# A change to a kernel

A Trainium2 kernel in Tile. Each change is traced through the code before it is run; then its result is given, and at the end why.

## The inputs

From the reference program:

~~~python
D_MODEL = 1024
BATCH = 1
SEQ = 256
DEPTH = 2
HEAD_DIM = 64
A_HEADS = 4
MOBA_BLOCK = 256
MOBA_TOPK = 3
MOBA_Q_CHUNK = 128
B_HEADS = 8
B_KV_HEADS = 2
WINDOW = 128
C_HEADS = 4
SB_Q_BLOCK = 128
MEM_LEN = 256
X_HEADS = 4
X_HEAD_DIM = 128
D_FF = 2816
N_EXPERTS = 8
TOP_K = 2
D_FF_EXPERT = 3584
ROPE_THETA = 10000.0
EPS = 1e-6
N_BRANCH = 3
A_W = A_HEADS * HEAD_DIM
B_QW = B_HEADS * HEAD_DIM
B_KVW = B_KV_HEADS * HEAD_DIM
C_W = C_HEADS * HEAD_DIM
X_W = X_HEADS * X_HEAD_DIM
IN_W = 3 * A_W + B_QW + 2 * B_KVW + 3 * C_W + N_BRANCH * D_MODEL
N_DENSE = (DEPTH + 1) // 2
N_MOE = DEPTH // 2
kernel_name = "hybrid_moba_swa_stickbreak_gated_moe"
F32 = jnp.float32
_drawn_inputs = setup_inputs
def setup_inputs(seed: int = 0) -> dict:
    key = jax.random.key(seed)
    ks = jax.random.split(key, 24)
    def w(k, shape, fan_in):
        return jax.random.normal(k, shape, F32) * (fan_in ** -0.5)
    def gain(k, shape):
        return 1.0 + 0.02 * jax.random.normal(k, shape, F32)
    return {
        "x": jax.random.normal(ks[0], (BATCH, SEQ, D_MODEL), F32),
        "mem": jax.random.normal(ks[1], (BATCH, MEM_LEN, D_MODEL), F32),
        "norm_mix": gain(ks[2], (DEPTH, D_MODEL)),
        "w_in": w(ks[3], (DEPTH, D_MODEL, IN_W), D_MODEL),
        "w_proj_a": w(ks[4], (DEPTH, A_W, D_MODEL), A_W),
        "w_proj_b": w(ks[5], (DEPTH, B_QW, D_MODEL), B_QW),
        "w_proj_c": w(ks[6], (DEPTH, C_W, D_MODEL), C_W),
        "w_mix_out": w(ks[7], (DEPTH, D_MODEL, D_MODEL), D_MODEL),
        "sinks": 0.5 * jax.random.normal(ks[8], (DEPTH, B_HEADS), F32),
        "norm_cross": gain(ks[9], (DEPTH, D_MODEL)),
        "norm_mem": gain(ks[10], (DEPTH, D_MODEL)),
        "w_xq": w(ks[11], (DEPTH, D_MODEL, X_W), D_MODEL),
        "w_xkv": w(ks[12], (DEPTH, D_MODEL, 2 * X_W), D_MODEL),
        "w_xo": w(ks[13], (DEPTH, X_W, D_MODEL), X_W),
        "norm_ffn": gain(ks[14], (DEPTH, D_MODEL)),
        "ffn_gate": w(ks[15], (N_DENSE, D_MODEL, D_FF), D_MODEL),
        "ffn_up": w(ks[16], (N_DENSE, D_MODEL, D_FF), D_MODEL),
        "ffn_down": w(ks[17], (N_DENSE, D_FF, D_MODEL), D_FF),
        "moe_router": w(ks[18], (N_MOE, D_MODEL, N_EXPERTS), D_MODEL),
        "moe_gate": w(ks[19], (N_MOE, N_EXPERTS, D_MODEL, D_FF_EXPERT), D_MODEL),
        "moe_up": w(ks[20], (N_MOE, N_EXPERTS, D_MODEL, D_FF_EXPERT), D_MODEL),
        "moe_down": w(ks[21], (N_MOE, N_EXPERTS, D_FF_EXPERT, D_MODEL), D_FF_EXPERT),
        "final_norm": gain(ks[22], (D_MODEL,)),
    }
def setup_inputs(seed=0):
    import zlib
    import numpy as np
    out = dict(_drawn_inputs(seed))
    spreads = {}
    factors = {'sinks': 4.112,
     'norm_cross': 4.447,
     'norm_mem': 2.782,
     'final_norm': 7.996,
     'norm_ffn': 2.719}
    for name, (base, spread) in spreads.items():
        noise = np.random.default_rng([zlib.crc32(name.encode()), seed]).standard_normal(out[name].shape)
        drawn = base * np.exp(spread * noise) if base else spread * noise
        out[name] = jnp.asarray(drawn.astype(out[name].dtype))
    for name, factor in factors.items():
        out[name] = (out[name] * factor).astype(out[name].dtype)
    return out
~~~

## The kernel

This version passes the check below. Parts that the changes do not touch are left out, as marked.

~~~python
import math
from contextlib import ExitStack
import concourse.bass as bass
import concourse.tile as tile
from concourse import mybir
from concourse.masks import make_identity
from concourse._compat import with_exitstack
F32 = mybir.dt.float32
F32R = mybir.dt.float32r
I32 = mybir.dt.int32
BF16 = mybir.dt.bfloat16
AF = mybir.ActivationFunctionType
ALU = mybir.AluOpType
AX = mybir.AxisListType
PSUM = bass.MemoryType.PSUM
P = 128
D = 1024
KC = D // P
S = 256
NT = S // P
D_FF = 2816
N_EXP = 8
D_FFE = 3584
FG = 512
EPS = 1e-6
NEG = -1e30
FAR = 1000.0
TB = 32
# ... lines 29 to 36 stand in the diff
    def __init__(self, tc, ctx):
        self.moe_phase = False
        self.tc = tc
        self.nc = tc.nc
        self.ctx = ctx
        self.const = ctx.enter_context(tc.tile_pool(name="const", bufs=1))
        self.rawp = ctx.enter_context(tc.tile_pool(name="rawp", bufs=RAW1))
        self.raws = [self.rawp] * RAW1
        self.early = {}
        self.g0 = 56
        self.gate(None, None, 0)
    def raw_tile(self):
        pool = self.raws.pop(0)
        self.raws.append(pool)
        return pool.tile([P, 2048], F32, tag="raw", name="raw")
    def split(self, raw):
# ... lines 53 to 55 left out
        a = nc.scalar.activation(wh, raw, AF.Copy)
        self.nsplit += 1
        b = nc.vector.tensor_tensor(wl, raw, wh.bitcast(F32), op=ALU.subtract)
# ... lines 59 to 62 left out
    def behind(self, i, ref):
        if ref is not None:
            self.tc.add_manual_dep(i.ins, ref.ins.name, mybir.DependencyInfo(
                mybir.DependencyClass.NoSync, mybir.DependencyReason.DATA), reason="order")
# ... lines 67 to 69 left out
        raw = self.raw_tile()[:, :1024]
        fill(raw.rearrange("p (a b) -> p a b", a=a))
        return tuple(w.rearrange("p (a b) -> p a b", a=a) for w in self.split(raw))
    def load_rows(self, w2d, k0, nk, c0, ncol, pieces=1):
        if self.early:
            key = (w2d.tensor.name, w2d.offset, k0, c0)
            if key in self.early:
                return self.early.pop(key)
        raw = self.raw_tile()
        self.load(raw, w2d, k0, nk, c0, ncol, pieces)
        return raw
    def load_early(self, raw, w2d, k0, nk, c0, ncol, pieces=1):
        self.load(raw, w2d, k0, nk, c0, ncol, pieces)
        self.early[w2d.tensor.name, w2d.offset, k0, c0] = raw
    def load(self, raw, w2d, k0, nk, c0, ncol, pieces):
        n = nk // pieces
        for i in range(0, nk, n):
            self.nc.sync.dma_start(
                raw.rearrange("p (k f) -> p k f", k=nk)[:, i:i + n, :],
                w2d[(k0 + i) * P:(k0 + i + n) * P, c0:c0 + ncol].rearrange("(k p) f -> p k f", p=P))
    def split_rows(self, w2d, k0, nk, c0, ncol, pieces=1):
        raw = self.load_rows(w2d, k0, nk, c0, ncol, pieces)
# ... lines 92 to 107 left out
    def unit(self, w2d, c0, hT, transposed, name):
        hH, hL = hT
        halves = self.split_rows(w2d, 0, KC, c0, 256)
        ps = self.mm_tile(name).rearrange("p (a b) -> p a b", a=2)
        for i in range(2):
            s = slice(i * P, (i + 1) * P)
            for k in range(KC):
                wh, wl = halves[k // 4]
                kk = k % 4
                if transposed:
                    self.mm3(ps[:, i, :], wh[:, kk, s], wl[:, kk, s], hH[:, k, :], hL[:, k, :],
                             k == 0, k == KC - 1)
                else:
                    self.mm3(ps[:, i, :], hH[:, k, s], hL[:, k, s], wh[:, kk, :], wl[:, kk, :],
                             k == 0, k == KC - 1)
        return ps
    def rms_scale(self, xs, name, ref=None):
        nc = self.nc
        ss = self.small.tile([P, 2, NT], F32, tag="ss", name=f"ss{name}")
        for n in range(2):
            for t in range(NT):
                a = nc.scalar.activation(self.junk(), xs[t][:, 512 * n:512 * n + 512], AF.Square,
                                         accum_out=ss[:, n, t:t + 1])
                self.behind(a, ref)
        return self.rms_of(ss, name)
# ... lines 133 to 144 left out
    def row_bcast(self, r, name):
        nc = self.nc
        rm = self.work.tile([P, NT, P], F32, tag="rm", name="rm", bufs=1)
        ps = self.pt_tile("ps_bc")
        for t in range(NT):
            nc.scalar.activation(rm[:, t, :], self.ones, AF.Copy, scale=r[:, t:t + 1])
            nc.tensor.matmul(ps[:, t * P:(t + 1) * P], rm[:, t, :], self.ident, start=True, stop=True)
        bc = self.small.tile([P, S], F32, tag="bc", name=f"bc{name}")
        nc.scalar.activation(bc, ps[:, :S], AF.Copy)
        return bc
    def gained_T(self, xs, g0, name, first=False):
        nc = self.nc
        hH = self.tT.tile([P, KC, S], F32R, tag="tH", name=f"tH{name}")
        hL = self.tT.tile([P, KC, S], F32R, tag="tL", name=f"tL{name}")
        for c2 in range(KC // 2):
            ps = self.pt_tile("ps_xT").rearrange("p (a b) -> p a b", a=2)
            for j in range(2):
                c = 2 * c2 + j
                for t in range(NT):
                    nc.tensor.transpose(ps[:, j, t * P:(t + 1) * P], xs[t][:, c * P:(c + 1) * P], self.ident)
            for j in range(2):
                c = 2 * c2 + j
                g = self.gT[:, g0 + c:g0 + c + 1]
                a = nc.scalar.activation(hH[:, c, :], ps[:, j, :], AF.Copy, scale=g)
                b = nc.vector.scalar_tensor_tensor(hL[:, c, :], ps[:, j, :], g, hH[:, c, :].bitcast(F32),
                                                   op0=ALU.mult, op1=ALU.subtract)
# ... lines 171 to 174 left out
    def split_y(self, ps):
        yH = self.act.tile([P, 2, S], F32R, tag="yH", name="yH", bufs=4)
        yL = self.act.tile([P, 2, S], F32R, tag="yL", name="yL", bufs=4)
        self.split_2(yH, yL, ps)
        return yH, yL
    def split_2(self, outH, outL, ps):
        a = self.nc.scalar.activation(outH, ps, AF.Copy)
        b = self.nc.vector.tensor_tensor(outL, ps, outH.bitcast(F32), op=ALU.subtract)
        self.last_split = a, b
    def constants(self, rope_tab, gains, x, w_router, w_in):
        nc = self.nc
        self.xs = [self.const.tile([P, D], F32, name=f"x{t}") for t in range(NT)]
        for t in range(NT):
            nc.sync.dma_start(self.xs[t], x[0, t * P:(t + 1) * P, :])
        grows = []
        for i in range(2):
            rows = self.work.tile([16 + 32 * i, P], F32, tag="gs", name="grows")
            for j, g in enumerate(gains[i:3 * i + 1]):
                (nc.sync if i else nc.scalar).dma_start(rows[j * 16:(j + 1) * 16, :],
                                                        g.rearrange("l (c p) -> (l c) p", p=P))
            grows.append(rows)
            if i == 0:
                self.load_early(self.raw_tile(), w_in, 0, KC, 0, 256, 2)
        self.tab = self.cst.tile([P, NT, 2, 64], F32, name="tab")
        nc.sync.dma_start(self.tab, rope_tab.rearrange("(t p) a f -> p t a f", p=P))
        self.wr = self.const.tile([P, KC, N_EXP], F32, name="wr")
        nc.sync.dma_start(self.wr, w_router.rearrange("(k p) e -> p k e", p=P))
        self.lg = self.const.tile([P, NT, N_EXP], F32, name="lg")
        self.sel = self.const.tile([P, NT, N_EXP], F32, name="sel")
        self.pos = self.const.tile([P, NT, N_EXP], F32, name="pos")
        self.ident = self.const.tile([P, P], F32, name="ident")
        make_identity(nc, self.ident)
        self.ones = self.const.tile([P, P], F32, name="ones")
        nc.vector.memset(self.ones, 1.0)
        nc.scalar.activation(self.small.tile([P, 1], F32, tag="first", name="first", bufs=1), self.ones[:, :1], AF.Copy)
# ... lines 210 to 224 left out
        self.before = self.const.tile([P, P], F32, name="before")
        nc.gpsimd.affine_select(out=self.before, in_=self.ones, compare_op=ALU.is_ge, fill=0.0, base=-1,
                                pattern=[[1, P]], channel_multiplier=-1)
        self.slots = self.const.tile([P, P], F32, name="slots")
        nc.gpsimd.iota(self.slots, pattern=[[1, P]], base=int(FAR), channel_multiplier=0,
# ... lines 230 to 234 left out
        self.gT = self.const.tile([P, 64], F32, name="gT")
        for rows, c in zip(grows, (slice(0, 16), slice(16, 64))):
# ... lines 237 to 239 left out
            nc.vector.tensor_copy(self.gT[:, c], ps[:, :n])
    def rope(self, ps, t, tabr, out):
        nc = self.nc
        p3 = ps.rearrange("p (h d) -> p h d", d=64)
        nh = p3.shape[1]
# ... lines 245 to 247 left out
        rb = self.mix.tile([P, nh, 64], F32, tag="rb", name="rb", bufs=2)
        nc.vector.tensor_tensor(ra, p3, cos, op=ALU.mult)
        nc.vector.tensor_tensor(rb[:, :, 0:32], p3[:, :, 32:64], sin[:, :, 0:32], op=ALU.mult)
        nc.vector.tensor_tensor(rb[:, :, 32:64], p3[:, :, 0:32], sin[:, :, 32:64], op=ALU.mult)
        nc.gpsimd.tensor_tensor(out, ra, rb, op=ALU.add)
    def transposed(self, src, n, out):
        nc = self.nc
        for c0 in range(0, n, 2):
            m = min(2, n - c0)
            ps = self.pt_tile("ps_qT").rearrange("p (a b) -> p a b", a=2)
            for j in range(m):
                for t in range(NT):
                    nc.tensor.transpose(ps[:, j, t * P:(t + 1) * P], src(t, c0 + j), self.ident)
            nc.scalar.activation(out[:, c0:c0 + m, :], ps[:, :m, :], AF.Copy)
    def soft_group(self, qT, c0, kT, vcols, mask, sink):
        nc = self.nc
        lms = []
        for t in range(NT):
            nk = P * (t + 1)
            sc = [self.sc_tile(f"sc{p}") for p in range(2)]
            for j in range(2):
                for p in range(2):
                    pp = slice(64 * p, 64 * p + 64)
                    nc.tensor.matmul(sc[p][:, j * 256:j * 256 + nk], qT[pp, c0 + j, t * P:(t + 1) * P],
# ... lines 272 to 276 left out
            for p in range(2):
                for j in range(2):
                    i = 2 * p + j
                    nc.vector.tensor_tensor_reduce(
                        out=lm[:, i, :nk], in0=sc[p][:, j * 256:j * 256 + nk], in1=mk, scale=0.125,
                        scalar=-3.0e38 if sink is None else sink[:, i:i + 1], op0=ALU.add, op1=ALU.max,
# ... lines 283 to 287 left out
            if sink is not None:
# ... lines 289 to 294 left out
            lms.append(lm)
        y = self.pt_tile("ps_y").rearrange("p (a b) -> p a b", a=2)
        for j in range(2):
            pTs = []
            for p in range(2):
# ... lines 300 to 305 left out
                done = nc.scalar.activation(pT, ps[:, :384], AF.Copy)
                pTs.append(pT)
            last = None
            for kb, qs, c in ((0, slice(0, S), slice(0, 256)), (1, slice(P, S), slice(256, 384))):
                for p in range(2):
                    m = nc.tensor.matmul(y[64 * p:64 * p + 64, j, qs], vcols(p, j, kb), pTs[p][:, c],
                                         start=kb == 0, stop=kb == 1)
                    if last is None:
# ... lines 314 to 318 left out
    def stick_pair(self, qT, kT, v, c, y):
# ... lines 320 to 325 left out
        for kc, qc, zc in ((slice(0, P), slice(0, S), slice(0, 256)), (slice(P, S), slice(P, S), slice(256, 384))):
# ... lines 327 to 332 left out
        nc.scalar.activation(e, e, AF.Exp, scale=-1.0)
# ... lines 334 to 354 left out
    def mixer(self, l, w_in, w_pa, w_pb, w_pc, w_mo, sinks, mem, w_xkv):
# ... lines 356 to 392 left out
        ps = self.unit(w, 1280, hT, False, "ps_kvb")
# ... lines 394 to 403 left out
        nc.sync.dma_start(sk, bass.AP(tensor=sinks.tensor, offset=sinks.offset + 8 * l, ap=[[0, P], [1, 8]]))
# ... lines 405 to 410 left out
        m = self.mix.tile([P, KC, S], F32, tag="m", name="m")
        def merge(br, ys, loads, done):
            for cc in range(4):
# ... lines 414 to 416 left out
                nk = 2 * len(ys)
                for j in range(2):
                    for k in range(nk):
                        wh, wl, s = wk(k, j)
                        yH, yL = ys[k // 2]
# ... lines 422 to 425 left out
                nc.scalar.activation(gs, gs, AF.Tanh, scale=0.5)
# ... lines 427 to 433 left out
                if done is not None:
                    done(cc, mc)
        def wide(w2d):
            held = {}
            def load(cc):
                if cc % 2 == 0:
                    def fill(raw):
                        nc.sync.dma_start(raw, w2d[:, 256 * cc:256 * cc + 512].rearrange("(k p) f -> p k f", p=P))
                    held[0] = self.split_w(fill, 2, 512)
                wh, wl = held[0]
                return lambda k, j: (wh, wl, slice((cc % 2) * 256 + j * P, (cc % 2) * 256 + j * P + P))
            return load
        def load_b(cc):
# ... lines 447 to 451 left out
            return lambda k, j: (wh, wl, slice(j * P, j * P + P))
# ... lines 453 to 455 left out
        ps = self.unit(w, 1536, hT, True, "ps_qc")
        nc.vector.scalar_tensor_tensor(qcT, ps, 0.125, bc2, op0=ALU.mult, op1=ALU.mult)
        ps = self.unit(w, 1792, hT, True, "ps_kc")
        nc.vector.tensor_tensor(kcT, ps, bc2, op=ALU.mult)
# ... lines 460 to 465 left out
        mH = self.tT.tile([P, KC, S], F32R, tag="tH", name="mH")
        mL = self.tT.tile([P, KC, S], F32R, tag="tL", name="mL")
        def split_m(cc, mc):
            c2 = slice(2 * cc, 2 * cc + 2)
            nc.scalar.activation(mH[:, c2, :], mc, AF.Copy, scale=0.5)
            nc.vector.scalar_tensor_tensor(mL[:, c2, :], mc, 0.5, mH[:, c2, :].bitcast(F32),
                                           op0=ALU.mult, op1=ALU.subtract)
        merge(2, [yC], wide(w_pc[l]), split_m)
        self.mem_prep(l, mem)
        for u in range(4):
            ps = self.unit(w_mo[l], 256 * u, (mH, mL), False, "ps_mo")
            for t in range(NT):
                xc = self.xs[t][:, 256 * u:256 * u + 256]
                nc.vector.tensor_tensor(xc, xc, ps[:, t, :], op=ALU.add)
    def mem_prep(self, l, mem):
        nc = self.nc
        ms = []
        for t in range(NT):
            m = self.att.tile([P, D], F32, tag="a4", name="mem")
            nc.sync.dma_start(m, mem[0, t * P:(t + 1) * P, :])
            ms.append(m)
        self.mT = self.gained_T(ms, 32 + 8 * l, "mem")
        self.mr = self.rms_scale(ms, "mem")
# ... lines 489 to 496 left out
    def mem_v(self, l, w_xkv, u):
# ... lines 498 to 500 left out
        ps = self.unit(w_xkv[l], 512 + 256 * u, self.mT, False, "ps_vx")
        for t in range(NT):
            nc.scalar.activation(self.vx[:, t, 256 * u:256 * u + 256], ps[:, t, :], AF.Copy,
                                 scale=self.mr[:, t:t + 1])
    def cross(self, l, w_xq, w_xo, w_xkv):
        nc = self.nc
        scale = 128.0 ** -0.5
        hT = self.gained_T(self.xs, 16 + 8 * l, "crs")
        r = self.rms_scale(self.xs, "crs", self.last_T)
# ... lines 510 to 517 left out
        for t in range(NT):
# ... lines 519 to 523 left out
            for a in range(2):
                hs = slice(2 * a, 2 * a + 2)
# ... lines 526 to 530 left out
                nc.vector.tensor_scalar(nm[:, hs], mx[:, hs], -scale, None, op0=ALU.mult)
                for j in range(2):
                    h = 2 * a + j
                    nc.scalar.activation(lm[:, h, :], sc[a][:, j, :], AF.Exp, bias=nm[:, h:h + 1], scale=scale,
# ... lines 535 to 538 left out
            lms.append(lm)
        os = []
        for h2 in range(2):
            self.mem_v(l, w_xkv, h2)
            y = self.pt_tile("ps_ox").rearrange("p (a b) -> p a b", a=2)
            for j in range(2):
# ... lines 545 to 551 left out
                nc.scalar.activation(pT, ps, AF.Copy)
# ... lines 553 to 555 left out
            os.append(self.split_y(y))
        if l == 1:
            self.route(os)
        order = self.order if l == 1 else {}
        ps = [[mk("ps_xo") for mk in ms] for ms in ((self.sc_tile, self.mm_tile), (self.mm_tile, self.mm_tile))]
        kk = [self.split_rows(w_xo[l], 0, 4, 512 * ch, 512) for ch in range(2)]
        for kp in range(2):
            for ch in range(2):
                wh, wl = kk[ch][kp]
                oH, oL = os[kp]
                for t in range(NT):
                    s = slice(t * P, (t + 1) * P)
                    for k in range(2):
                        self.mm3(ps[ch][t], oH[:, k, s], oL[:, k, s], wh[:, k, :], wl[:, k, :],
                                 kp == 0 and k == 0, kp == 1 and k == 1, order.get((kp, ch, t)))
                    if kp == 1:
                        xc = self.xs[t][:, 512 * ch:512 * ch + 512]
                        nc.vector.tensor_tensor(xc, xc, ps[ch][t], op=ALU.add)
        if l == 0:
            self.route_prep(w_xo[1])
    def dense_ffn(self, l, w_gate, w_up, w_down, mem, w_xkv):
        nc = self.nc
        hT = self.gained_T(self.xs, 48 + 8 * l, "ffn", True)
        r = self.rms_scale(self.xs, "ffn", self.last_T)
# ... lines 580 to 583 left out
        def down(f, y):
            aH, aL = y
            wd = self.split_rows(w_down, 2 * f, 2, 0, D)
            order = [(j, t, n) for j in range(2) for t in range(NT) for n in range(2)]
            if f == nf - 1:
                order = [(j, t, n) for n in range(2) for t in range(NT) for j in range(2)]
            for j, t, n in order:
                wh, wl = wd[j]
                s = slice(t * P, (t + 1) * P)
                ns = slice(512 * n, 512 * n + 512)
                self.mm3(acc[t][n], aH[:, j, s], aL[:, j, s], wh[:, 0, ns], wl[:, 0, ns],
                         f == 0 and j == 0, f == nf - 1 and j == 1)
        pend = None
        for f in range(nf):
            gp = self.unit(w_gate, 256 * f, hT, True, "ps_fg")
            up = self.unit(w_up, 256 * f, hT, True, "ps_fu")
            if pend is not None:
                down(f - 1, pend)
# ... lines 602 to 607 left out
            pend = self.split_y(us)
        down(nf - 1, pend)
        for n in range(2):
            for t in range(NT):
                xc = self.xs[t][:, 512 * n:512 * n + 512]
                nc.vector.tensor_tensor(xc, xc, acc[t][n], op=ALU.add)
    def route_prep(self, w_xo):
        nc = self.nc
        g0 = self.g0
        wg = self.small.tile([P, KC, N_EXP], F32, tag="wg", name="wg", bufs=1)
        nc.vector.tensor_tensor(wg, self.wr, self.gT[:, g0:g0 + KC, None].to_broadcast([P, KC, N_EXP]), op=ALU.mult)
        ws = self.small.tile([P, KC, 2 * N_EXP], F32R, tag="wgs", name="wgs", bufs=1)
        nc.vector.tensor_copy(ws[:, :, :N_EXP], wg)
        nc.vector.tensor_tensor(ws[:, :, N_EXP:], wg, ws[:, :, :N_EXP].bitcast(F32), op=ALU.subtract)
        mt = self.sc_tile("ps_mt")
        for c in range(KC):
# ... lines 624 to 630 left out
            self.split_2(oH, oL, ps)
            nc.tensor.matmul(mt[:2 * N_EXP, :], ws[:, c, :], oH, start=c == 0, stop=False)
            nc.tensor.matmul(mt[:2 * N_EXP, :], ws[:, c, :], oL, start=False, stop=c == KC - 1)
        ms = self.att.tile([2 * N_EXP, 512], F32, tag="a4", name="ms")
        nc.scalar.activation(ms, mt[:2 * N_EXP, :], AF.Copy)
        ps = self.sc_tile("ps_m")
# ... lines 637 to 645 left out
        nc.vector.tensor_tensor(mx[:, :, N_EXP:], m, mx[:, :, :N_EXP].bitcast(F32), op=ALU.subtract)
    def route(self, os):
        nc = self.nc
        g0 = self.g0
        xgT = [self.att.tile([P, KC // 2, S], F32, tag="a4", name=f"xgT{i}") for i in range(2)]
        for c2 in range(KC // 2):
            ps = self.mm_tile("ps_xr").rearrange("p (a b) -> p a b", a=2)
            for j in range(2):
                c = 2 * c2 + j
                for t in range(NT):
                    nc.tensor.transpose(ps[:, j, t * P:(t + 1) * P], self.xs[t][:, c * P:(c + 1) * P], self.ident)
            for j in range(2):
                c = 2 * c2 + j
                g = self.gT[:, g0 + c:g0 + c + 1]
                if j == 0:
                    nc.vector.tensor_scalar(xgT[c // 4][:, c % 4, :], ps[:, j, :], g, None, op0=ALU.mult)
                else:
                    nc.scalar.activation(xgT[c // 4][:, c % 4, :], ps[:, j, :], AF.Copy, scale=g)
        lT = self.sc_tile("ps_lT")[:N_EXP, :S]
        for k in range(KC):
# ... lines 666 to 671 left out
        nc.scalar.activation(ls, lT, AF.Copy)
        ps = self.pt_tile("ps_lg")[:, :NT * N_EXP].rearrange("p (t e) -> p t e", t=NT)
        for t in range(NT):
            tr = nc.tensor.transpose(ps[:, t], ls[:, t * P:(t + 1) * P], self.ident[:N_EXP, :N_EXP])
        lg = self.lg
        nc.vector.tensor_copy(lg, ps)
        shape = [P, NT, N_EXP, N_EXP]
        lj = lg[:, :, None, :].to_broadcast(shape)
        le = lg[:, :, :, None].to_broadcast(shape)
        gt = self.work.tile(shape, F32, tag="mt", name="gt")
        eq = self.work.tile(shape, F32, tag="gs", name="eq")
        nc.vector.tensor_tensor(gt, lj, le, op=ALU.is_gt)
        nc.vector.tensor_tensor(eq, lj, le, op=ALU.is_equal)
        nc.vector.tensor_tensor(eq, eq, self.lt[:, None, :, :].to_broadcast(shape), op=ALU.mult)
        nc.vector.tensor_tensor(gt, gt, eq, op=ALU.add)
        rank = self.small.tile([P, NT, N_EXP], F32, tag="rank", name="rank", bufs=1)
        nc.vector.tensor_reduce(rank, gt, axis=AX.X, op=ALU.add)
        nc.vector.tensor_scalar(self.sel, rank, 2.0, None, op0=ALU.is_lt)
        ps = self.pt_tile("ps_pos")[:, :NT * N_EXP].rearrange("p (t e) -> p t e", t=NT)
# ... lines 691 to 698 stand in the diff
        nc.vector.scalar_tensor_tensor(self.pos, ps, FAR, self.sel, op0=ALU.add, op1=ALU.mult)
        self.order_experts(cnt)
    def numbers(self):
        m = N_EXP - 1
        self.num, self.numT = (self.rank.tile([P, m, m], F32, name=n) for n in ("num", "numT"))
        self.nc.gpsimd.iota(self.num, pattern=[[0, m], [1, m]], base=1, channel_multiplier=0,
                            allow_small_or_imprecise_dtypes=True)
        for i, r in enumerate(RANKS):
            self.nc.gpsimd.memset(self.numT[:, i, :], r + 1.0)
    def order_experts(self, ps):
        nc = self.nc
        m = N_EXP - 1
        shape = [P, m, m]
        def small(name, shape=shape, dt=F32):
            return self.rank.tile(shape, dt, name=name)
        cnt = small("cnt", [P, N_EXP])
        nc.vector.tensor_copy(cnt, ps)
        lj = cnt[:, None, 1:].to_broadcast(shape)
        le = cnt[:, 1:, None].to_broadcast(shape)
        gt, eq = small("cgt"), small("ceq")
        nc.vector.tensor_tensor(gt, lj, le, op=ALU.is_gt)
        nc.vector.tensor_tensor(eq, lj, le, op=ALU.is_equal)
# ... lines 721 to 727 left out
        nc.vector.tensor_tensor(self.at, place[:, None, 1:].to_broadcast(shape), self.numT, op=ALU.is_equal)
        self.pos2 = small("pos2", [P, NT, N_EXP])
        self.by_place(self.pos2, self.pos)
        ids = small("ids", [P, m])
        tmp = self.rank.tile(shape, F32, tag="bp", name="bp", bufs=2)
        nc.vector.tensor_tensor(tmp, self.at, self.num, op=ALU.mult)
        nc.vector.tensor_reduce(ids, tmp, axis=AX.X, op=ALU.add)
        self.ids = small("idi", [P, m], I32)
        nc.vector.tensor_copy(self.ids, ids)
        self.cap = small("cap", [P, N_EXP])
        nc.vector.tensor_scalar(self.cap, place, BIG - 0.5, -(CAPS[0] - min(CAPS)), op0=ALU.is_gt, op1=ALU.mult)
        nc.vector.tensor_scalar(self.cap, self.cap, float(CAPS[0]), None, op0=ALU.add)
        nc.vector.tensor_tensor(cnt, cnt, self.cap, op=ALU.subtract)
        cm = small("cm", [P, 1])
        nc.vector.tensor_reduce(cm, cnt, axis=AX.X, op=ALU.max)
        nc.vector.tensor_scalar(cm, cm, float(CAPS[0]), None, op0=ALU.add)
        self.cnt = small("cnti", [P, 1], I32)
        nc.vector.tensor_copy(self.cnt, cm)
    def by_place(self, out, a):
        nc = self.nc
        m = N_EXP - 1
        nc.vector.tensor_copy(out[:, :, 0:1], a[:, :, 0:1])
        for t in range(NT):
            tmp = self.rank.tile([P, m, m], F32, tag="bp", name="bp", bufs=2)
            nc.vector.tensor_tensor(tmp, self.at, a[:, t, None, 1:].to_broadcast([P, m, m]), op=ALU.mult)
# ... lines 753 to 767 stand in the diff
        nc.gpsimd.memset(self.segs, -1.0)
        for s, c, n, f in ((0, 0, 96, 0), (1, 96, 32, 0), (2, 0, 64, 32), (2, 64, 64, 32), (3, 0, 64, 0),
                           (3, 64, 64, 0)):
            nc.gpsimd.tensor_copy(self.segs[:, s, c:c + n], self.slots[:, f:f + n])
        lg = self.lg
        self.cw = self.rt.tile([P, NT, N_EXP], F32, name="cw")
        mx = self.small.tile([P, NT], F32, tag="mx", name="mx")
        for t in range(NT):
            nc.vector.tensor_scalar(lg[:, t, :], lg[:, t, :], self.r[:, t:t + 1], None, op0=ALU.mult)
        nc.vector.tensor_reduce(mx, lg, axis=AX.X, op=ALU.max, negate=True)
        for t in range(NT):
            ex = self.small.tile([P, N_EXP], F32, tag="ex", name="ex")
            nc.scalar.activation(ex, lg[:, t, :], AF.Exp, bias=mx[:, t:t + 1])
            nc.vector.tensor_tensor(ex, ex, self.sel[:, t, :], op=ALU.mult)
            sm = self.small.tile([P, 2], F32, tag="sm", name="sm")
            nc.vector.tensor_reduce(sm[:, 0:1], ex, axis=AX.X, op=ALU.add)
            nc.vector.reciprocal(sm[:, 1:2], sm[:, 0:1])
            nc.vector.tensor_scalar(self.cw[:, t, :], ex, sm[:, 1:2], None, op0=ALU.mult)
        self.cw2 = self.rt.tile([P, NT, N_EXP], F32, name="cw2")
# ... lines 787 to 819 stand in the diff
        m = 3 if big else 1
        cT = self.moe.tile([P, 3, S], F32R, tag="cT", name="cT", bufs=2)
        ss = []
        for t in range(NT):
            s = self.ch.tile([P, 3, P], F32, tag=f"R{t}", name=f"R{t}")
            nc.vector.tensor_scalar(s[:, :m, :], self.segs[:, :3] if big else self.segs[:, 3:],
                                    self.pos2[:, t, i:i + 1], None, op0=ALU.is_equal)
            ss.append(s)
        for g0 in range(0, m, 2):
            n = min(2, m - g0)
            ps = self.tr_tile("ps_c").rearrange("p (a s) -> p a s", a=2)
            for a in range(n):
                for t in range(NT):
                    nc.tensor.transpose(ps[:, a, t * P:(t + 1) * P], ss[t][:, g0 + a, :], self.ident)
            nc.scalar.activation(cT[:, g0:g0 + n, :], ps[:, :n, :], AF.Copy)
        return cT
    def gate_up(self, i, gT, f0, fw, wg, wu):
        nc = self.nc
        nb = CAPS[i] // TB
        w = fw // 2
        nk = 2048 // fw
        ps = [self.ps_gu.tile([P, 512], F32, tag=f"gu{b}", name=f"ps_gu{b}") for b in range(nb)]
        for k in range(KC):
            if k % nk == 0:
                src = [self.load_rows(a, k, nk, f0, fw).rearrange("p (k s h c) -> p k h s c", k=nk, s=2, h=2)
                       for a in (wg, wu)]
            for b in range(nb):
                for q in range(4):
                    nc.tensor.matmul(ps[b][TB * q:TB * q + TB, :w].rearrange("p (s c) -> p s c", s=2),
                                     gT[:, k, TB * b:TB * b + TB], src[q // 2][:, k % nk, q % 2],
                                     start=k == 0, stop=k == KC - 1)
        return ps
    def act_group(self, ps, w):
        nc = self.nc
        n = w // 64
        aT = self.work.tile([P, 8, 96], F32, tag="aT", name="aT")
        for b in range(len(ps)):
            tmp = self.work.tile([P, 512], F32, tag="tmp", name="tmp")
            nc.scalar.activation(tmp[64:, :w], ps[b][:64, :w], AF.Silu)
            sl = self.work.tile([P, 256], F32, tag="sl", name="sl", bufs=3)
            for s in range(2):
                c = slice(w // 2 * s, w // 2 * s + w // 2)
                nc.vector.tensor_tensor(sl[64 * s:64 * s + 64, :w // 2], ps[b][64:, c], tmp[64:, c], op=ALU.mult)
            nc.vector.transpose(aT[:, :n, TB * b:TB * b + TB],
                                sl[:, :w // 2].rearrange("p (r i) -> p i r", i=n))
        return aT
    def down(self, i, f0, fw, aT, y, wd):
        nc = self.nc
        n = fw // P
        rows = wd[f0:f0 + fw, :].rearrange("(p i) f -> p i f", i=n)
        for i0 in range(0, n, 2):
            raw = self.raw_tile()
            nc.sync.dma_start(raw.rearrange("p (i f) -> p i f", i=2), rows[:, i0:i0 + 2, :])
            first, last = f0 == 0 and i0 == 0, f0 + fw == D_FFE and i0 + 2 == n
            if CAPS[i] == 96:
# ... lines 875 to 878 left out
            for m, q, j, b, half in units:
                nc.tensor.matmul(y[m][TB * q:TB * q + TB, :], aT[:, i0 + j, TB * b:TB * b + TB],
                                 raw[:, j * D + 512 * half:j * D + 512 * half + 512],
                                 start=first and (m == 1 or j == 0), stop=last and (m == 1 or j == 1))
    def scatter(self, i, y, cT):
        nc = self.nc
        parts = []
        for m in range(len(y)):
            yH = self.moe.tile([P, 512], F32R, tag=f"yH{m}", name=f"yH{m}")
            yL = self.moe.tile([P, 512], F32R, tag=f"yL{m}", name=f"yL{m}")
            self.split_2(yH, yL, y[m])
            parts.append((yH, yL))
        for n in range(2):
            if len(y) == 2:
                srcs = (((0, 0, slice(P)),), ((1, 0, slice(P)), (2, 1, slice(P))))[n]
            else:
                srcs = ((0, 0, slice(64 * n, 64 * n + 64)),)
            for t in range(NT):
                ps = self.tr_tile("ps_sc")
                ms = [(s, a, r) for s, m, r in srcs for a in parts[m]]
                for j, (s, a, r) in enumerate(ms):
                    nc.tensor.matmul(ps, cT[r, s, t * P:(t + 1) * P], a[r], start=j == 0, stop=j == len(ms) - 1)
                xc = self.xs[t][:, 512 * n:512 * n + 512]
# ... lines 902 to 908 stand in the diff
            i, f0, fw, aT, y, cT, w = pend
# ... lines 910 to 935 stand in the diff
        n = nc.values_load(self.cnt[0:1, 0:1], min_val=0, max_val=S)
        with tc.If(n > CAPS[0]):
            with ExitStack() as st:
                sb = st.enter_context(tc.tile_pool(name="ov", bufs=1))
                raws = st.enter_context(tc.tile_pool(name="ovraw", bufs=2))
                ps1 = st.enter_context(tc.tile_pool(name="ovps1", bufs=2, space=PSUM))
                ps2 = st.enter_context(tc.tile_pool(name="ovps2", bufs=1, space=PSUM))
                with tc.For_i(0, N_EXP, 1) as e:
                    for first in range(0, S - min(CAPS), P):
                        self.overflow_expert(e, first, wg, wu, wd, sb, raws, ps1, ps2)
                    for a in (self.pos, self.cw, self.cap[:, None, :]):
                        tmp = sb.tile([P, NT, N_EXP - 1], F32, tag="shift", name="shift")[:, :a.shape[1]]
                        nc.vector.tensor_copy(tmp, a[:, :, 1:])
                        nc.vector.tensor_copy(a[:, :, :N_EXP - 1], tmp)
                self.finish(out)
    def overflow_expert(self, e, first, wg, wu, wd, sb, raws, ps1, ps2):
        nc = self.nc
        ng = D_FFE // FG
# ... lines 954 to 961 stand in the diff
            for j in range(4):
# ... lines 963 to 969 stand in the diff
                nc.vector.tensor_scalar(gT[:, c, :], ps[:, j, :], self.gT[:, self.g0 + c:self.g0 + c + 1], None,
                                        op0=ALU.mult)
        ps = ps1.tile([P, 512], F32, tag="t", name="t_c")
        for t in range(NT):
            nc.tensor.transpose(ps[:, t * P:(t + 1) * P], ch[:, t, :], self.ident)
        cT = sb.tile([P, S], F32, name="cT2")
        nc.vector.tensor_copy(cT, ps[:, :S])
        y = ps2.tile([P, 2, 512], F32, tag="y", name="t_y")
        for g in range(ng):
            gu = []
            for w in (wg, wu):
                ps = ps2.tile([P, FG], F32, tag=f"u{len(gu)}", name="t_gu")
                for k2 in range(KC // 2):
                    raw = raws.tile([P, 2, FG], F32, tag="raw", name="raw2")
                    nc.sync.dma_start(raw, w[bass.ds(e, 1), 2 * k2 * P:(2 * k2 + 2) * P, g * FG:(g + 1) * FG]
                                      .rearrange("o (k p) f -> p (o k) f", p=P))
                    for j in range(2):
                        k = 2 * k2 + j
                        nc.tensor.matmul(ps, gT[:, k, :], raw[:, j, :], start=k == 0, stop=k == KC - 1)
                gu.append(ps)
            a = sb.tile([P, FG], F32, name="a2")
# ... lines 991 to 995 left out
            aT = sb.tile([P, FG], F32, name="aT2")
            nc.vector.tensor_copy(aT, ps)
            for c in range(FG // P):
                raw = raws.tile([P, D], F32, tag="raw", name="raw2")
                r0 = g * FG + c * P
                nc.sync.dma_start(raw, wd[bass.ds(e, 1), r0:r0 + P, :].rearrange("o p f -> p (o f)"))
# ... lines 1002 to 1004 left out
        ysb = sb.tile([P, D], F32, name="ysb2")
        nc.vector.tensor_copy(ysb, y.rearrange("p a b -> p (a b)"))
        for n in range(2):
            for t in range(NT):
                ps = ps1.tile([P, 512], F32, tag="t", name="t_sc")
                nc.tensor.matmul(ps, cT[:, t * P:(t + 1) * P], ysb[:, n * 512:(n + 1) * 512], start=True, stop=True)
                xc = self.xs[t][:, 512 * n:512 * n + 512]
                nc.vector.scalar_tensor_tensor(xc, ps, self.cw[:, t, 0:1], xc, op0=ALU.mult, op1=ALU.add)
    def load_final(self, final_norm):
        self.gbf = self.fin.tile([P, D], F32, name="gbf")
        self.nc.sync.dma_start(self.gbf, bass.AP(tensor=final_norm.tensor, offset=final_norm.offset,
                                                 ap=[[0, P], [1, D]]))
    def finish(self, out):
# ... lines 1018 to 1020 left out
        for n in range(2):
            for t in range(NT):
                xc = self.xs[t][:, 512 * n:512 * n + 512]
# ... lines 1024 to 1027 left out
                else:
                    nc.vector.tensor_tensor_reduce(out=o[n][t], in0=xc, in1=xc, scale=1.0, scalar=0.0,
                                                   op0=ALU.mult, op1=ALU.add, accum_out=ss[:, n, t:t + 1])
        r = self.rms_of(ss, "fin", xg)
        for t in range(NT):
            nc.scalar.activation(o[0][t], o[0][t], AF.Copy, scale=r[:, t:t + 1])
            nc.vector.scalar_tensor_tensor(o[1][t], self.xs[t][:, 512:], r[:, t:t + 1], self.gbf[:, 512:],
# ... lines 1035 to 1038 left out
def kernel_body(ctx, tc, x, mem, norm_mix, w_in, w_proj_a, w_proj_b, w_proj_c, w_mix_out, sinks,
# ... lines 1040 to 1042 left out
    def pool(st, name, bufs, **kw):
        return st.enter_context(tc.tile_pool(name=name, bufs=bufs, reuse_waits="tile", **kw))
    with ExitStack() as p1:
        k.ps_mm = p1.enter_context(tc.tile_pool(name="ps_mm", bufs=3, space=PSUM))
        k.ps_pt = p1.enter_context(tc.tile_pool(name="ps_pt", bufs=3, space=PSUM))
        k.ps_sc = p1.enter_context(tc.tile_pool(name="ps_sc", bufs=2, space=PSUM))
# ... lines 1049 to 1053 left out
        k.small = p1.enter_context(tc.tile_pool(name="small", bufs=2))
        k.splp = p1.enter_context(tc.tile_pool(name="splp", bufs=6))
        with ExitStack() as pc:
            k.cst = pc.enter_context(tc.tile_pool(name="cst", bufs=1, side="right"))
            k.constants(rope_tab, (norm_mix, norm_cross, norm_mem, norm_ffn), x, moe_router[0], w_in[0])
            for l in range(2):
# ... lines 1060 to 1062 left out
                if l == 0:
                    with ExitStack() as pr:
                        k.raws += [pool(pr, "rawf", RAW2 - 1, side="right")] * (RAW2 - 1)
                        k.cross(0, w_xq, w_xo, w_xkv)
                        k.dense_ffn(0, ffn_gate[0], ffn_up[0], ffn_down[0], mem, w_xkv)
                    k.raws = [k.rawp] * RAW1
        raw2 = pool(ctx, "raw2", RAW2, side="right")
        k.raws = [k.rawp] * RAW1 + [raw2] * RAW2
        k.rank = pool(ctx, "rank", 1, side="right")
        k.numbers()
        k.cross(1, w_xq, w_xo, w_xkv)
    with ExitStack() as p2:
        k.rt = pool(p2, "rt", 1, side="right")
# ... lines 1076 to 1089 stand in the diff
        k.fin = pool(p2, "fin", 1, side="right")
        k.load_final(final_norm)
        k.finish(out)
        k.overflow(moe_gate[0], moe_up[0], moe_down[0], out)
_INS = ['x', 'mem', 'norm_mix', 'w_in', 'w_proj_a', 'w_proj_b', 'w_proj_c', 'w_mix_out', 'sinks',
        'norm_cross', 'norm_mem', 'w_xq', 'w_xkv', 'w_xo', 'norm_ffn', 'ffn_gate', 'ffn_up', 'ffn_down',
        'moe_router', 'moe_gate', 'moe_up', 'moe_down', 'final_norm']
_OUTS = [((1, 256, 1024), 'float32')]
# ... lines 1098 to 1103 left out
def kernel(**inputs):
# ... lines 1105 to 1113 left out
    for name, a in given.items():
        arrays[f"in_{name}_dram"] = a
        args.append(nc.dram_tensor(f"in_{name}_dram", a.shape, _mybir.dt.from_np(a.dtype), kind="ExternalInput").ap())
    for i, (shape, dtype) in enumerate(_OUTS):
        dt = _mybir.dt.from_np(_np.dtype(dtype))
        args.append(nc.dram_tensor(f"out_{i}_dram", shape, dt, kind="ExternalOutput").ap())
# ... lines 1120 to 1124 left out
~~~

## The check

Each version is built for the chip and then run in the instruction-level simulator with its race detector on. The run must end, and the outputs must be finite and agree with the reference within bounds. A version can fail by a data race, a semaphore race, a deadlock, NaN or inf, wrong values, a read of memory that it has not written, or a refusal by the build. The simulator fills memory that was never written with NaN and refuses most reads of bytes that still belong to an earlier tile. Tile gives a tile its slot at its first write; tiles of one tag take their slots in the order in which the code first writes them, while other ready work may be reordered; a deadlock over slots is found when the kernel is built.

## Change 1, to the kernel above

~~~diff
--- before.py
+++ after.py
@@ -29,8 +29,11 @@
 RANKS = (4, 0, 1, 5, 2, 3, 6)
 BIG = 5
 CAPS = (96,) + tuple(96 if r < BIG - 1 else 64 for r in RANKS)
+SETS = ((0,), (1, 2, 3), (4, 5), (6, 7))
 GROUPS = ((0, 1024), (1024, 1024), (2048, 1024), (3072, 512))
-RAW1, RAW2, RAW3 = 3, 4, 8
+_HEAD = [(0, 0), (0, 1), (1, 0), (0, 2), (1, 1), (0, 3), (1, 2), (1, 3)]
+STEPS = [(i, GROUPS[g]) for i, g in _HEAD + [(i, g) for i in range(2, N_EXP) for g in range(len(GROUPS))]]
+RAW1, RAW2 = 3, 4
 AHEAD = 4
 TC_KW = dict(schedule_with_timeline_sim=True)
 class Trunk:
@@ -691,8 +694,8 @@
         for t in range(NT):
             nc.tensor.matmul(ps[:, t], self.before, self.sel[:, t, :], start=True, stop=t == 0)
             if t:
-                pos = nc.tensor.matmul(ps[:, t], self.ones, self.sel[:, 0, :], start=False, stop=True)
-        self.order = {(1, 0, 0): tr, (1, 0, 1): tr, (1, 1, 1): pos}
+                nc.tensor.matmul(ps[:, t], self.ones, self.sel[:, 0, :], start=False, stop=True)
+        self.order = {(1, 0, 0): tr, (1, 0, 1): tr}
         cnt = self.pt_tile("ps_cnt")[:, :N_EXP]
         for t in range(NT):
             nc.tensor.matmul(cnt, self.ones, self.sel[:, t, :], start=t == 0, stop=t == NT - 1)
@@ -753,15 +756,20 @@
             nc.vector.tensor_reduce(out[:, t, 1:], tmp, axis=AX.X, op=ALU.add)
     def split_x(self):
         nc = self.nc
-        r = self.r = self.rms_scale(self.xs, "moe")
         self.xnH = [self.rt.tile([P, D], F32R, name=f"xnH{t}") for t in range(NT)]
         self.xnL = [self.rt.tile([P, D], F32R, name=f"xnL{t}") for t in range(NT)]
         for n in range(2):
             for t in range(NT):
                 c = slice(512 * n, 512 * n + 512)
-                nc.scalar.activation(self.xnH[t][:, c], self.xs[t][:, c], AF.Copy, scale=r[:, t:t + 1])
-                nc.vector.scalar_tensor_tensor(self.xnL[t][:, c], self.xs[t][:, c], r[:, t:t + 1],
-                                               self.xnH[t][:, c].bitcast(F32), op0=ALU.mult, op1=ALU.subtract)
+                self.split_2(self.xnH[t][:, c], self.xnL[t][:, c], self.xs[t][:, c])
+        r = self.r = self.rms_scale(self.xs, "moe")
+        self.rb = []
+        for t in range(NT):
+            h, l = (self.rt.tile([P, P], F32R, name=f"rb{a}{t}") for a in "HL")
+            nc.scalar.activation(h, self.ones, AF.Copy, scale=r[:, t:t + 1])
+            nc.vector.scalar_tensor_tensor(l, self.ones, r[:, t:t + 1], h.bitcast(F32), op0=ALU.mult,
+                                           op1=ALU.subtract)
+            self.rb.append((h, l))
     def route_weights(self):
         nc = self.nc
         self.segs = self.rt.tile([P, 4, P], F32, name="segs")
@@ -787,33 +795,53 @@
         self.by_place(self.cw2, self.cw)
     def tr_tile(self, name):
         return self.ps_tr.tile([P, 512], F32, tag="tr", name=name)
-    def gather(self, i0):
-        nc = self.nc
-        caps = CAPS[i0:i0 + 2]
-        n = sum(caps)
+    def gather(self, places):
+        nc = self.nc
+        offs, n = {}, 0
+        for i in places:
+            offs[i] = n
+            n += CAPS[i]
         ch = []
         for t in range(NT):
-            s = self.ch.tile([P, 192], F32R, tag=f"S{t}", name=f"S{t}")
-            for i, c in enumerate(caps):
-                nc.vector.tensor_scalar(s[:, i * caps[0]:i * caps[0] + c], self.slots[:, :c],
-                                        self.pos2[:, t, i0 + i:i0 + i + 1], None, op0=ALU.is_equal)
+            s = self.ch.tile([P, 256], F32R, tag=f"S{t}", name=f"S{t}", bufs=1)
+            for i, o in offs.items():
+                nc.vector.tensor_scalar(s[:, o:o + CAPS[i]], self.slots[:, :CAPS[i]],
+                                        (self.pos2 if i else self.pos)[:, t, i:i + 1], None, op0=ALU.is_equal)
             ch.append(s[:, :n])
-        gT = self.hg.tile([P, KC, 192], F32, tag="hg", name="hg")
-        for c2 in range(KC // 2):
-            ps = self.tr_tile("ps_hg")[:, :2 * n].rearrange("p (a s) -> p a s", a=2)
-            for j in range(2):
-                c = slice((2 * c2 + j) * P, (2 * c2 + j + 1) * P)
+        gT = self.hg.tile([P, KC, 256], F32, tag="hg", name="hg")
+        per = 4 if n <= 128 else 2
+        held = []
+        for c0 in range(0, KC, per):
+            ps = self.tr_tile("ps_hg")[:, :per * n].rearrange("p (a s) -> p a s", a=per)
+            for j in range(per):
+                c = slice((c0 + j) * P, (c0 + j + 1) * P)
                 for m in range(2 * NT):
                     h = (self.xnH, self.xnL)[m % 2][m // 2]
                     nc.tensor.matmul(ps[:, j, :], h[:, c], ch[m // 2], start=m == 0, stop=m == 2 * NT - 1)
-            for j in range(2):
-                c = 2 * c2 + j
-                g = self.gT[:, self.g0 + c:self.g0 + c + 1]
-                if j == 0:
-                    nc.scalar.activation(gT[:, c, :n], ps[:, j, :], AF.Copy, scale=g)
+            if c0 == 0:
+                if places[0] == 0:
+                    pr = self.ps_gu.tile([P, 512], F32, tag="gu2", name="ps_rg")[:, :n]
                 else:
-                    nc.vector.tensor_scalar(gT[:, c, :n], ps[:, j, :], g, None, op0=ALU.mult)
-        return gT[:, :, :caps[0]], gT[:, :, caps[0]:n]
+                    pr = self.tr_tile("ps_rg")[:, :n]
+                held.append(ps)
+                continue
+            if held:
+                rg = self.rgather(pr, ch, n)
+                self.gather_out(gT, held.pop(), 0, rg)
+            self.gather_out(gT, ps, c0, rg)
+        return {i: gT[:, :, o:o + CAPS[i]] for i, o in offs.items()}
+    def rgather(self, pr, ch, n):
+        for m in range(2 * NT):
+            self.nc.tensor.matmul(pr, self.rb[m // 2][m % 2], ch[m // 2], start=m == 0, stop=m == 2 * NT - 1)
+        rg = self.hg.tile([P, 256], F32, tag="rg", name="rg", bufs=1)[:, :n]
+        self.nc.scalar.activation(rg, pr, AF.Copy)
+        return rg
+    def gather_out(self, gT, ps, c0, rg):
+        n = rg.shape[1]
+        for j in range(ps.shape[1]):
+            c = c0 + j
+            self.nc.vector.scalar_tensor_tensor(gT[:, c, :n], ps[:, j, :], self.gT[:, self.g0 + c:self.g0 + c + 1],
+                                                rg, op0=ALU.mult, op1=ALU.mult)
     def back(self, i):
         nc = self.nc
         big = CAPS[i] == 96
@@ -902,7 +930,7 @@
                 nc.vector.scalar_tensor_tensor(xc, ps, self.cw2[:, t, i:i + 1], xc, op0=ALU.mult, op1=ALU.add)
     def experts(self, wg, wu, wd):
         nc = self.nc
-        nxt = self.gather(0)
+        gTs = self.gather(SETS[0])
         self.route_weights()
         pend = None
         def finish_step():
@@ -910,26 +938,26 @@
             self.down(i, f0, fw, aT, y, w)
             if f0 + fw == D_FFE:
                 self.scatter(i, y, cT)
-        for i in range(N_EXP):
-            if i % 2 == 0:
-                gTs = nxt
-            if i == 0:
-                ws = [w[0] for w in (wg, wu, wd)]
-            else:
-                e = nc.values_load(self.ids[0:1, i - 1:i], engines=(mybir.EngineType.SP,), min_val=1,
-                                   max_val=N_EXP - 1)
-                ws = [w[bass.ds(e, 1)].rearrange("o a b -> (o a) b") for w in (wg, wu, wd)]
-            for f0, fw in GROUPS:
-                ps = self.gate_up(i, gTs[i % 2], f0, fw, *ws[:2])
-                if pend is not None:
-                    finish_step()
-                if f0 == 0:
-                    cT = self.back(i)
-                    y = [self.ps_y.tile([P, 512], F32, tag=f"y{m}", name=f"ps_ey{m}")
-                         for m in range(2 if CAPS[i] == 96 else 1)]
-                    if i % 2 == 1 and i + 1 < N_EXP:
-                        nxt = self.gather(i + 1)
-                pend = (i, f0, fw, self.act_group(ps, fw // 2), y, cT, ws[2])
+        ws, ys, cTs = {}, {}, {}
+        for i, (f0, fw) in STEPS:
+            if f0 == 0:
+                if i == 0:
+                    ws[i] = [w[0] for w in (wg, wu, wd)]
+                else:
+                    e = nc.values_load(self.ids[0:1, i - 1:i], engines=(mybir.EngineType.SP,), min_val=1,
+                                       max_val=N_EXP - 1)
+                    ws[i] = [w[bass.ds(e, 1)].rearrange("o a b -> (o a) b") for w in (wg, wu, wd)]
+            ps = self.gate_up(i, gTs[i], f0, fw, *ws[i][:2])
+            if pend is not None:
+                finish_step()
+            if f0 == 0:
+                cTs[i] = self.back(i)
+                ys[i] = [self.ps_y.tile([P, 512], F32, tag=f"y{m}", name=f"ps_ey{m}")
+                         for m in ((0, 1) if CAPS[i] == 96 else (2,))]
+                for places in SETS[1:]:
+                    if places[0] == i + 1:
+                        gTs.update(self.gather(places))
+            pend = (i, f0, fw, self.act_group(ps, fw // 2), ys[i], cTs[i], ws[i][2])
         finish_step()
     def overflow(self, wg, wu, wd, out):
         nc, tc = self.nc, self.tc
@@ -954,8 +982,10 @@
         far = sb.tile([P, P], F32, name="far")
         nc.vector.tensor_scalar(far, self.slots, float(first), self.cap[:, 0:1], op0=ALU.add, op1=ALU.add)
         ch = sb.tile([P, NT, P], F32, name="ch")
+        chr_ = sb.tile([P, NT, P], F32, name="chr")
         for t in range(NT):
             nc.vector.tensor_scalar(ch[:, t, :], far, self.pos[:, t, 0:1], None, op0=ALU.is_equal)
+            nc.vector.tensor_scalar(chr_[:, t, :], ch[:, t, :], self.r[:, t:t + 1], None, op0=ALU.mult)
         gT = sb.tile([P, KC, P], F32, name="gT2")
         for c4 in range(KC // 4):
             ps = ps1.tile([P, 4, P], F32, tag="t", name="t_hg")
@@ -963,7 +993,7 @@
                 c = slice((4 * c4 + j) * P, (4 * c4 + j + 1) * P)
                 for i in range(2 * NT):
                     h = (self.xnH, self.xnL)[i % 2][i // 2]
-                    nc.tensor.matmul(ps[:, j, :], h[:, c].bitcast(F32), ch[:, i // 2, :],
+                    nc.tensor.matmul(ps[:, j, :], h[:, c].bitcast(F32), chr_[:, i // 2, :],
                                      start=i == 0, stop=i == 2 * NT - 1)
             for j in range(4):
                 c = 4 * c4 + j
@@ -1076,14 +1106,16 @@
         k.small = pool(p2, "small2", 2, side="right")
         k.work = pool(p2, "work2", 2, side="right")
         with ExitStack() as p3:
-            raw3 = pool(p3, "raw3", RAW3)
+            raw3 = [pool(p3, f"raw3{i}", 1) for i in range(6)]
+            k.moe = pool(p3, "moe", 1)
+            k.hg = pool(p3, "hg", 2)
+            raw3.append(pool(p3, "raw36", 1))
             k.ch = pool(p3, "ch", 2)
-            k.hg = pool(p3, "hg", 2)
-            k.moe = pool(p3, "moe", 1)
+            raw3.append(pool(p3, "raw37", 1))
             k.ps_gu = pool(p3, "ps_gu", 1, space=PSUM)
             k.ps_y = pool(p3, "ps_y", 1, space=PSUM)
-            k.ps_tr = pool(p3, "ps_tr", 3, space=PSUM)
-            k.raws += [raw3] * RAW3
+            k.ps_tr = pool(p3, "ps_tr", 2, space=PSUM)
+            k.raws += [raw3[i] for i in (1, 3, 0, 2, 4, 5, 6, 7)]
             k.moe_phase = True
             k.split_x()
             k.experts(moe_gate[0], moe_up[0], moe_down[0])
~~~

### Trace

1. Hunks in order.
 - Constants: adds `SETS`, `_HEAD`, `STEPS`; drops `RAW3`.
 - `route`: drops the name `pos` and the key `(1, 1, 1)` from `self.order`.
 - `split_x`: xnH/xnL now hold unscaled x; adds four [128,128] F32R tiles in `self.rb`.
 - `gather`: takes sets of places; S tiles become 256 wide with bufs=1, hg becomes 256 wide, a new `rg` tag appears, `pr` lies in tag "gu2" or "tr", and "tr" holds grouped chunks.
 - `rgather` and `gather_out`: new helpers.
 - `experts`: step order from `STEPS`, dicts `ws`, `ys`, `cTs`, and tag y2 for 64-slot places.
 - `overflow_expert`: adds `chr_`.
 - Pools: raw3 split into eight one-slot pools, `ps_tr` from 3 to 2.

2. Constants. RANKS = (4,0,1,5,2,3,6), and a place has 96 slots where r < 4. So CAPS = (96, 64, 96, 96, 64, 96, 96, 64). The sets are then 96; 64+96+96 = 256; 64+96 = 160; 96+64 = 160. All fit the 256-wide S and hg tiles. `STEPS` holds 8 + 6·4 = 32 pairs, the same 32 as before, each place's groups in rising order.

3. `route`. Does anything index the missing key? The reader is `order.get((kp, ch, t))`, which gives None, and `behind` tests `if ref is not None`. The matmul still executes without a name. Closed as far as the printed lines go.

4. `split_x`. `split_2` reads xs in SBUF, with ScalarE writing outH and VectorE writing outL: legal operands. `rb` is written from `self.ones` and r after `rms_scale`; `self.ones` was set in `constants`. Each h+l is r[p] on every column, so `rb.T @ S` gives r at the selected token on all 128 output partitions. With unscaled x gathered, the product ps · g · rg equals the old value. `self.r` is set before `route_weights` reads it, since `split_x` runs before `experts`. Closed.

5. PSUM banks. gu0, gu1, gu2 take 3 (nb = 96/32). y0, y1, y2 take 3, against 2 before. "tr" takes 2, against 3 before. The sum is 8, which is all the banks that the Trainium skill's PSUM page gives per partition. So the tag "tr" has exactly two slots and no bank is spare.

6. First gather, places (0,), n = 96. `per = 4 if n <= 128 else 2` gives 4; c0 runs over 0 and 4. A chunk uses 4·96 = 384 fp32 of a 512 bank. At c0 = 0, ps takes tr slot A, pr is the "gu2" tile, and the loop continues. At c0 = 4, ps takes tr slot B. Then `rgather` writes pr in gu2, ScalarE copies it to rg, and `gather_out` reads A and then B. Three live PSUM tiles, but one is in another tag. gate_up(0) takes gu2 later, once rg's copy has read pr. This gather completes.

7. Second gather. In `experts` at i = 0, f0 = 0, `places[0] == i + 1` holds for (1, 2, 3), so n = 256 and per = 2. c0 runs 0, 2, 4, 6. How many tr tiles are alive before the first release?
 - c0 = 0: the matmuls write ps0 (2·256 = 512 fp32, one bank): tr slot A. The branch sets `pr = self.tr_tile("ps_rg")[:, :n]`, with no write yet, then `held.append(ps)` and `continue`.
 - c0 = 2: a new `ps = self.tr_tile("ps_hg")`; its matmuls are written by the code before `if held:`, so ps2 takes slot B.
 - Then `rg = self.rgather(pr, ch, n)`, whose matmuls are the first write of pr. It needs a third slot in a tag with bufs=2.

8. Can A or B be freed without pr? ps0's only reader is `self.gather_out(gT, held.pop(), 0, rg)`. ps2's only reader is `self.gather_out(gT, ps, c0, rg)`. Both read rg, and rg is written only by `self.nc.scalar.activation(rg, pr, AF.Copy)`, after pr's four matmuls. So pr waits for A or B, and A and B wait for rg, which waits for pr: a closed cycle.

9. Could reordering put pr before ps2? The `tile()` call for pr does come before that of ps2, but a slot is taken at first write, and tiles of one tag are first written in code order: ps0, ps2, pr. So ps2 takes slot B on every schedule. Earlier tr tiles are no help: back(0)'s `ps_c` is read by its cT copy and released, which leaves exactly the two slots. The gu2 choice does not apply here, since `places[0]` is 1.

10. The later sets (4,5) and (6,7), n = 160, also have per = 2 and take the tr branch, so they meet the same cycle at their c0 = 2.

11. Remaining places, `experts`. hg has two slots: set 0, set (1,2,3), then (4,5) at i = 3, when place 0 has ended, and (6,7) at i = 5, when places 1 to 3 have ended. cT has bufs=2: places 0 and 1 overlap, and back(2) comes after `finish_step` of (1,3), so these close. Place 0 uses y0/y1 and place 1 uses y2, so their interleaved sums have separate banks. `ws[i]` is set at f0 = 0 before later groups read it.

12. `gather_out` has one PSUM tensor input (ps), with rg in SBUF and the gain a [P,1] scalar: legal under the PSUM page's rule of one PSUM tensor input for VectorE. `self.pos` in place of pos2 for place 0 matches, as `by_place` copies column 0.

13. `overflow_expert`: `chr_` is written for both t before the matmuls, and scaling the one-hot by r restores the normalised row; cT still comes from the unscaled `ch`. Closed.

14. SBUF growth per partition: hg +4096, rg +1024, rb +2048, S −1024, so +6144 bytes. Raw pools keep eight slots of 8 KiB. The total cannot be formed from the printed lines, so no refusal is claimed.

15. The finding of steps 7 to 9 is certain on every schedule: three mutually dependent tiles of tag "tr" in two slots. No wrong value or unwritten read was found beside it; space stays an open, weaker possibility. Such a cycle over slots is found when the kernel is built, so the forecast is a deadlock.

Verdict before the run: it deadlocks (chance of passing: 3 in 100).

### Result

The version deadlocked.

~~~text
DeadlockException: Deadlock detected!
Tile S0_10690 (needed by I-10691, InstTensorScalarPtr from kernel.py::808) is waiting for a slot of tag 'S0' (without tag= or offset=, a tile's tag is its name) of pool 'ch' (bufs=1); all of that tag's slots are held by S0_8520.
Tile S1_10693 (needed by I-10694, InstTensorScalarPtr from kernel.py::808) is waiting for a slot of tag 'S1' (without tag= or offset=, a tile's tag is its name) of pool 'ch' (bufs=1); all of that tag's slots are held by S1_8524.
Tile raw_9021 (needed by I-9022, InstDMACopy from kernel.py::90) is waiting for a slot of tag 'raw' (without tag= or offset=, a tile's tag is its name) of pool 'raw31' (bufs=1); all of that tag's slots are held by raw_8821.
Tile R0_10674 (needed by I-10675, InstTensorScalarPtr from kernel.py::853) is waiting for a slot of tag 'R0' (without tag= or offset=, a tile's tag is its name) of pool 'ch' (bufs=2); all of that tag's slots are held by R0_8938, R0_9895.
Tile R1_10676 (needed by I-10677, InstTensorScalarPtr from kernel.py::853) is waiting for a slot of tag 'R1' (without tag= or offset=, a tile's tag is its name) of pool 'ch' (bufs=2); all of that tag's slots are held by R1_8940, R1_9897.
Tile ps_rg_8538 (needed by I-8548, InstMatmult from kernel.py::835) is waiting for a slot of tag 'tr' of pool 'ps_tr' (bufs=2); all of that tag's slots are held by ps_hg_8529, ps_hg_8539.
Tile raw_9047 (needed by I-9048, InstDMACopy from kernel.py::90) is waiting for a slot of tag 'raw' (without tag= or offset=, a tile's tag is its name) of pool 'raw33' (bufs=1); all of that tag's slots are held by raw_8823.
Tile raw_9049 (needed by I-9050, InstDMACopy from kernel.py::90) is waiting for a slot of tag 'raw' (without tag= or offset=, a tile's tag is its name) of pool 'raw30' (bufs=1); all of that tag's slots are held by raw_8841.
[cut]
~~~

## Trying a fix

Steps 7 to 9 found this fault: ps_rg_8538 waits at line 835 for tag 'tr' (bufs=2), held by ps_hg_8529 and ps_hg_8539. The repair writes and copies `pr` before the second chunk; step 10's sets take the same branch. The list is cut.

~~~diff
--- before.py
+++ after.py
@@ -822,8 +822,7 @@
                 if places[0] == 0:
                     pr = self.ps_gu.tile([P, 512], F32, tag="gu2", name="ps_rg")[:, :n]
-                else:
-                    pr = self.tr_tile("ps_rg")[:, :n]
-                held.append(ps)
-                continue
+                    held.append(ps)
+                    continue
+                rg = self.rgather(self.tr_tile("ps_rg")[:, :n], ch, n)
             if held:
                 rg = self.rgather(pr, ch, n)
~~~

For later sets, the first chunk and `ps_rg` fill the two slots. The copy to `rg` frees one and `gather_out` the other, before either is needed again. Place 0 keeps its held chunk with gu2. No tile or byte is added. The S, R and raw waits look downstream of the blocked gather. Remaining risks are the unprinted SBUF total and a fault hidden by the deadlock; neither shows in the printed order. Chance of passing: 86 in 100.

The patched version passed the check.

The pass confirms the order of `rgather` before the second chunk, and that nothing hidden behind the cycle fails the check; no chip ran it. The patch cures the fault and adds no tile. For the sets after the first it gives up writing the second chunk ahead of `pr`, an overlap that two slots could not hold. Place 0 keeps its held chunk, and the same branch mends sets (4, 5) and (6, 7).

## Why change 1 failed

A tile takes its slot at its first write, and tiles of one tag are first written in code order. Both rules come from the stated check, and they put `pr` last although its `tile()` call comes earlier. Before the change the release of a chunk did not wait for a later tile of its tag: each `ps_hg` was scaled by the gain alone, and `ps_tr` had three slots.

On a chip. The build stops while the instructions are being ordered, so no program exists and nothing reaches a chip.

The trace in hindsight. The forecast was right. Step 7 decided it by walking c0 = 0 and c0 = 2, and steps 8 and 9 closed the cycle. Recounted: CAPS, the set sums 96, 256, 160 and 160, the eight PSUM banks, and the sum 4096 + 1024 + 2048 − 1024 = 6144 bytes hold. That sum is the growth in the expert phase. Step 14 does not list `chr_`, which adds 1024 bytes per partition to pool `ov`, opened after the expert pools are closed. The failing run did not test step 10 by itself, since the gather before those sets was already stuck; the patch covers them too. Step 3 rested on left-out lines, and step 14 left the space total open. The patched version has the same allocations, so its build settles that there is room.

To carry over. When a change makes the release of held tiles depend on a new tile of the same tag, count the tiles of that tag that are first written before that new tile's own first write, not before its `tile()` call, and that cannot be released until it has been read. If the count reaches bufs, the new tile never gets a slot.
